# A change to a kernel

A Trainium2 kernel in raw Bass. Each change is traced through the code before it is run; then its result is given, and at the end why.

## The inputs

From the reference program:

~~~python
D_MODEL = 2048
BATCH = 1
SEQ = 512
DEPTH = 1
DEC_BATCH = 8
DEC_SEQ = 4
PAST_LEN = 4096
PAGE_SIZE = 128
D_MIX = D_MODEL
D_POOL = D_MIX // 2
POOL_WINDOWS = (2, 4, 8, 16)
POOL_GROUP = D_POOL // len(POOL_WINDOWS)
MAX_WIN = max(POOL_WINDOWS)
POOL_STATE = MAX_WIN - 1
D_SGU = D_MIX - D_POOL
SGU_HEADS = 8
SGU_HEAD_DIM = D_SGU // SGU_HEADS
CHUNK = 128
D_IN = D_POOL + 2 * D_SGU
MEM_LEN = 256
MEM_HEADS = 4
MEM_HEAD_DIM = D_MODEL // MEM_HEADS
PEER_HEADS = 8
PEER_N_KEYS = 128
PEER_N_EXPERTS = PEER_N_KEYS * PEER_N_KEYS
PEER_QUERY_DIM = 256
PEER_HALF = PEER_QUERY_DIM // 2
PEER_TOPK = 16
PEER_BLOCK = 128
ALPHA = (2.0 * DEPTH) ** 0.25
BETA = (8.0 * DEPTH) ** -0.25
LN_EPS = 1e-5
kernel_name = "hybrid_pool_sgu_peer_mem_decode_step"
_drawn_inputs = setup_inputs
def setup_inputs(seed: int = 0) -> dict:
    key = jax.random.key(seed)
    ks = jax.random.split(key, 32)
    def nrm(k, shape, scale=1.0):
        return jax.random.normal(k, shape, dtype=jnp.float32) * scale
    L, D = DEPTH, D_MODEL
    return {
        'x_prompt': nrm(ks[0], (BATCH, SEQ, D)),
        'x_sample': nrm(ks[1], (DEC_BATCH, DEC_SEQ, D)),
        'mem_prompt': nrm(ks[2], (BATCH, MEM_LEN, D)),
        'cache_pool': nrm(ks[3], (L, DEC_BATCH, POOL_STATE, D_POOL)),
        'cache_mem_k': nrm(ks[4], (L, DEC_BATCH, MEM_LEN, MEM_HEADS, MEM_HEAD_DIM)),
        'cache_mem_v': nrm(ks[5], (L, DEC_BATCH, MEM_LEN, MEM_HEADS, MEM_HEAD_DIM), BETA),
        'w_in': nrm(ks[6], (L, D, D_IN), D ** -0.5),
        'pool_w': nrm(ks[7], (L, len(POOL_WINDOWS), POOL_GROUP, POOL_GROUP), POOL_GROUP ** -0.5),
        'pool_scale': 1.0 + nrm(ks[8], (L, D_POOL), 0.02),
        'sgu_ln_g': 1.0 + nrm(ks[9], (L, D_SGU), 0.02),
        'sgu_ln_b': nrm(ks[10], (L, D_SGU), 0.02),
        'sgu_w': nrm(ks[11], (L, SGU_HEADS, CHUNK, CHUNK), CHUNK ** -0.5),
        'sgu_b': 1.0 + nrm(ks[12], (L, SGU_HEADS, CHUNK), 0.02),
        'w_out': nrm(ks[13], (L, D_MIX, D), BETA * D_MIX ** -0.5),
        'ln1_g': 1.0 + nrm(ks[14], (L, D), 0.02),
        'ln1_b': nrm(ks[15], (L, D), 0.02),
        'w_mq': nrm(ks[16], (L, D, D), D ** -0.5),
        'w_mk': nrm(ks[17], (L, D, D), D ** -0.5),
        'w_mv': nrm(ks[18], (L, D, D), BETA * D ** -0.5),
        'w_mo': nrm(ks[19], (L, D, D), BETA * D ** -0.5),
        'ln2_g': 1.0 + nrm(ks[20], (L, D), 0.02),
        'ln2_b': nrm(ks[21], (L, D), 0.02),
        'peer_wq': nrm(ks[22], (L, D, PEER_HEADS * PEER_QUERY_DIM), D ** -0.5),
        'peer_subkeys': nrm(ks[23], (L, 2, PEER_N_KEYS, PEER_HALF), PEER_HALF ** -0.5),
        'peer_u': nrm(ks[24], (L, PEER_N_EXPERTS, D), D ** -0.5),
        'peer_v': nrm(ks[25], (L, PEER_N_EXPERTS, D), BETA),
        'ln3_g': 1.0 + nrm(ks[26], (L, D), 0.02),
        'ln3_b': nrm(ks[27], (L, D), 0.02),
    }
def setup_inputs(seed=0):
    import zlib
    import numpy as np
    out = dict(_drawn_inputs(seed))
    spreads = {}
    factors = {'sgu_ln_g': 7.86,
     'sgu_ln_b': 8.426,
     'sgu_b': 2.792,
     'ln3_g': 24.166,
     'ln3_b': 23.602,
     'pool_scale': 3.002}
    for name, (base, spread) in spreads.items():
        noise = np.random.default_rng([zlib.crc32(name.encode()), seed]).standard_normal(out[name].shape)
        drawn = base * np.exp(spread * noise) if base else spread * noise
        out[name] = __import__('jax').numpy.asarray(drawn.astype(out[name].dtype))
    for name, factor in factors.items():
        out[name] = (out[name] * factor).astype(out[name].dtype)
    return out
~~~

## The kernel

This version passes the check below. Parts that the changes do not touch are left out, as marked.

~~~python
from contextlib import ExitStack
import concourse.bass as bass
from concourse import mybir
ALU = mybir.AluOpType
ACT = mybir.ActivationFunctionType
AX = mybir.AxisListType
F32 = mybir.dt.float32
FR = mybir.dt.float32r
U32 = mybir.dt.uint32
P = 128
D = 2048
KC = D // P
# ... lines 13 to 16 left out
T = SEQ + NS
# ... lines 18 to 22 left out
SH = 8
MEM = 256
MT = MEM // P
# ... lines 26 to 45 left out
MK0, MV0, V0, U0, A0, WO0, MQ0, MO0, WQ0, NPANEL = 0, 16, 32, 40, 48, 56, 72, 88, 104, 120
BASE = 16512
XB = KC * T * 4
H_HI, H_LO, Y_HI, Y_LO = (BASE + n * XB for n in range(4))
RAW = BASE + 4 * XB
W_HI = RAW + 2 * D * 4
W_LO = W_HI + 2 * D * 4
# ... lines 53 to 55 left out
def program(nc, a, o):
    ctx = ExitStack()
    with ctx:
# ... lines 59 to 71 left out
        raw = at("raw", RAW, [P, 2, KC, P])
        w_hi = at("w_hi", W_HI, [P, 2, KC, P], FR)
        w_lo = at("w_lo", W_LO, [P, 2, KC, P], FR)
# ... lines 75 to 100 left out
        streams = [(MK0, row_blocks(a["w_mk"][0]), 0, 16), (MV0, row_blocks(a["w_mv"][0]), 0, 16),
                   (V0, w_in, 16, 8), (U0, w_in, 8, 8), (A0, w_in, 0, 8),
                   (WO0, panels(a["w_out"][0]), 0, 16), (MQ0, panels(a["w_mq"][0]), 0, 16),
                   (MO0, panels(a["w_mo"][0]), 0, 16), (WQ0, panels(a["peer_wq"][0]), 0, 16)]
        raw_in = [sem("raw_in0"), sem("raw_in1")]
        hi_ready = sem("hi_ready")
        lo_ready = sem("lo_ready")
        panel_done = sem("panel_done")
# ... lines 109 to 141 left out
        def pe_panel(pe, u, x_hi, x_lo, first=False, n=T, middle=None):
            s = u[1]
            pe.wait_ge(lo_ready, u[0] + 1)
# ... lines 145 to 147 left out
            for k in range(KC):
                if middle is not None and k == KC // 2:
                    middle()
                for w, x in ((w_hi, x_hi), (w_hi, x_lo), (w_lo, x_hi)):
                    for b, t0, t1 in parts:
                        last = nc.tensor.matmul(pp[s][:, b, 0:t1 - t0], w[:, s, k, :], x[:, k, t0:t1],
                                                start=(k == 0 and w is w_hi and x is x_hi),
                                                stop=(k == KC - 1 and w is w_lo))
            last.then_inc(panel_done, 1)
        def act_split(act, u, first=False):
            s = u[1]
            act.wait_ge(raw_in[s], u[2])
            if not first:
                act.wait_ge(panel_done, u[0] - 1)
            nc.scalar.activation(w_hi[:, s], raw[:, s], ACT.Copy).then_inc(hi_ready, 1)
        def act_split_ahead(act, u):
            s = u % 2
            act.wait_ge(raw_in[s], num(u)[2])
            act.wait_ge(panel_done, u - 2 - s)
            nc.scalar.activation(wx_hi[s][:, :, :], raw[:, s], ACT.Copy).then_inc(hi_ready, 1)
        def dve_split_ahead(dve, u):
            s = u % 2
            dve.wait_ge(hi_ready, u + 1)
            nc.vector.tensor_tensor(wx_lo[s][:, :, :], raw[:, s], wx_hi[s][:, :, :].bitcast(F32),
                                    ALU.subtract).then_inc(lo_ready, 1)
        def dve_split(dve, u):
            s = u[1]
            dve.wait_ge(hi_ready, u[0] + 1)
            nc.vector.tensor_tensor(w_lo[:, s], raw[:, s], w_hi[:, s].bitcast(F32),
                                    ALU.subtract).then_inc(lo_ready, 1)
        def num(u):
            return (u, u % 2, 16 * (u // 2 + 1))
# ... lines 180 to 182 left out
        def pairs(eng, u0, n, body, skip_first=0, skip_last=0, issued=0):
            for c in range(issued, skip_first):
                body(num(u0 + c), c)
            if n - skip_first - skip_last >= 2:
                assert skip_first % 2 == 0
                with eng.Fori(skip_first // 2, (n - skip_last) // 2) as i:
                    for d in range(2):
                        body(in_loop(u0, i, d), i * 2 + d)
            for c in range(n - skip_last, n):
                body(num(u0 + c), c)
# ... lines 193 to 219 left out
        def dve_norm(dve, nm, buf, lo_out=None, hi=None, after=None):
            nm.wait(dve, "mu_out", 1)
            for c in range(nm.n):
                nc.vector.tensor_tensor(buf[:, c, :], buf[:, c, :], flat(mu[:, :, :]), ALU.subtract).then_inc(nsem["xc"], 1)
# ... lines 224 to 226 left out
        def dve_apply(dve, nm, buf, lo_out=None, hi=None, after=None, less=False):
            nm.wait(dve, "std", 1)
            nc.vector.reciprocal(rs[:, :, :], rs[:, :, :])
            dve.drain()
            for c in range(nm.n + 2):
                if c < nm.n:
                    if c >= 2:
                        nm.wait(dve, "ya", c - 1)
                    if less:
                        nc.vector.tensor_tensor(buf[:, c, :], buf[:, c, :], flat(mu[:, :, :]), ALU.subtract)
                        dve.drain()
                    nc.vector.tensor_tensor(yt[:, c % 2, :], buf[:, c, :], flat(rs[:, :, :]), ALU.mult)\
                        .then_inc(nsem["yt"], 1)
                if lo_out is not None and c >= 2:
                    k = c - 2
                    nm.wait(dve, "hi", k + 1)
                    nc.vector.tensor_tensor(lo_out[:, k, :], ya[:, k % nm.slots, :], hi[:, k, :].bitcast(F32),
                                            ALU.subtract).then_inc(nsem["used"], 1)
# ... lines 245 to 255 left out
        def act_summed(act, u0, nm, split):
# ... lines 257 to 265 left out
            pairs(act, u0, KC, body, skip_first=4)
# ... lines 267 to 273 left out
        def dve_less_shift(nm, c, buf=r):
            nc.vector.tensor_tensor(buf[:, c, :], buf[:, c, :], flat(mu[:, :, :]), ALU.subtract).then_inc(nsem["xc"], 1)
        def dve_variance(dve, nm):
# ... lines 277 to 279 left out
            dve.drain()
            for b in range(2):
                last = nc.vector.scalar_tensor_tensor(rs[:, b, :], pt[b][:, 0:HT], EPS, rs[:, b, :], ALU.add, ALU.subtract)
# ... lines 283 to 287 left out
        row_tiles = [(a["mem_prompt"][0, t * P:(t + 1) * P, :], P, mem_hi, mem_lo, t * P) for t in range(MT)] + \
# ... lines 289 to 291 left out
        def row_views(m, part):
            _, rn, hi, lo, t0 = row_tiles[m // NG]
# ... lines 294 to 301 left out
        st = at("st", Y_HI + SH * T * 4, [P, SH, T])
# ... lines 303 to 433 left out
        xr = at("xr", H_HI, [P, KC, T])[:, :, 0:S]
        xs_r = at("xs_r", H_LO, [P, KC, T])[:, :, 0:S]
        ident_r = at("ident_r", CST + 1024, [P, P], FR)
        eix = at("eix", TMP + 20288, [P, P], U32)
        gw0 = at("gw0", TMP + 20800, [P, P])
        eixs = at("eixs", TMP + 21312, [P, NS], U32)
        gws = at("gws", TMP + 21440, [P, NS])
        s_s = at("s_s", TMP + 21568, [P, NS])
        wrs = at("wrs", TMP + 21696, [P, NS])
        alpha_s = at("alpha_s", TMP + 21824, [P, 8])
        rst = at("rst", TMP + 21856, [P, 5, 8])
        est = at("est", CST + 512, [NS, P], U32)
        gst = at("gst", CST + 1024, [NS, P])
        s_0 = at("s_0", CST + 512, [P, P])
        wr0 = at("wr0", CST + 1024, [P, P])
        gbuf = [at(f"gbuf{n}", Y_HI + 8192 * n, [P, D]) for n in range(NG_BUF)]
        row_g, row_b = gbuf[0], gbuf[1]
        fold = [None, gbuf[2], gbuf[3], gbuf[4]]
        y_row = [gbuf[2], gbuf[3], gbuf[4]]
        junk = gbuf[5]
        xr_done, xr_out = sem("xr_done"), sem("xr_out")
        smp_in = sem("smp_in")
        gath_in = [sem(f"gath_in{n}") for n in range(NG_BUF)]
        step_done, s_ge = sem("step_done"), sem("s_ge")
        tail_in, folded, rt_done, row_ready = sem("tail_in"), sem("folded"), sem("rt_done"), sem("row_ready")
        ln_act, ln_dve, out_done = sem("ln_act"), sem("ln_dve"), sem("out_done")
        ACT_LN = {x: n + 1 for n, x in enumerate("sum0 sq0 std0 sum1 sq1 std1 sum2 sum3 sq2 std2 sum4 sq3 std3 sq4 std4".split())}
        DVE_LN = {x: n + 1 for n, x in enumerate("mean0 var0 mean1 var1 mean2 mean3 var2 mean4 var3 var4".split())}
        U_S, U_0, V_S, V_0 = 0, NS, NS + P, 2 * NS + P
        NSTEP = 2 * (NS + P)
        def gate_columns(eng, column):
            for ht in range(2 * ND):
                i0 = PICK // 2 + 2 * ht
                if ht == 0:
                    for i in range(2):
                        for d in range(2):
                            column(i0 + i, d, (ht, i, d))
                else:
                    with eng.Fori(0, 2) as i:
                        for d in range(2):
                            column(i + i0, d, (ht, i, d))
        def group(gate, g):
            ht, i, d = gate
            return i * 8 + (16 * ht + 4 * d + g), i * 32 + (16 * d + 4 * g)
        @block.sync
        def _(sp):
            def rows_load(n):
                src, rn = row_tiles[n][:2]
                if n >= 3 and row_slot[n] < 3:
                    sp.wait_ge(tr_done, NG * (n - 2 if n < 6 else 3))
                sp.dma_start(rows[0:rn, row_slot[n], :], src).then_inc(row_in[row_slot[n]], 16)
            def panel_load(view, c0):
                def load(u, c):
                    if not isinstance(u[0], int) or u[0] >= 2:
                        sp.wait_ge(lo_ready, u[0] - 1)
                    sp.dma_start(raw[:, u[1]], view[:, :, c + c0, :]).then_inc(raw_in[u[1]], 16)
                return load
            panel_load(streams[0][1], 0)(num(0), 0)
            for n in range(2):
                rows_load(n)
            panel_load(streams[0][1], 0)(num(1), 1)
# ... lines 495 to 505 stand in the diff
                    rows_load(len(row_tiles) - 1)
                    pairs(sp, u0, n, load, skip_first=2, issued=2)
                elif u0 == MO0:
                    sp.wait_ge(panel_done, MQ0 + 3)
                    for b in range(DB):
                        if b >= 2:
                            sp.wait_ge(kr_tr, AH * (b - 1))
                        sp.dma_start(kv[:, b % 2], a["cache_mem_k"][0, b].rearrange("(t p) h d -> p t (h d)", p=P))\
                            .then_inc(kv_in[b % 2], 16)
                        if b == 2:
                            sp.wait_ge(kt_stored, 16)
                            sp.wait_ge(nat_stored[1], 16)
                            for x in range(2):
                                sp.dma_start(ktp[x][:, :, :], k_scr[8 * x:8 * x + 8].rearrange("c p m -> p c m")).then_inc(kvp_in, 16)
                    for b in range(DB):
                        if b < 2:
                            sp.wait_ge(kr_tr, AH * (DB - 1 + b))
                        for m in range(MT):
                            if b >= 2:
                                sp.wait_ge(sv_done, MT * (b - 2) + m + 1)
                            sp.dma_start(kv[:, b % 2, m, :],
                                         a["cache_mem_v"][0, b, m * P:(m + 1) * P].rearrange("p h d -> p (h d)"))\
                                .then_inc(v_in[b % 2][m], 16)
                        if b == 1:
                            sp.wait_ge(ks_done, DB * AH)
                            sp.wait_ge(kvp_in, 32)
                            for x in range(2):
                                sp.dma_start(vp[x][:, :], o["v"][0, 0, x * P:(x + 1) * P].rearrange("p h d -> p (h d)"))\
                                    .then_inc(kvp_in, 16)
                    sp.wait_ge(sv_done, MT * DB)
                    for c in range(2):
                        load(num(u0 + c), c)
                    pairs(sp, u0, n, load, skip_first=2, issued=2)
                else:
                    pairs(sp, u0, n, load)
            uv = a["peer_ut"]
            vv = a["peer_v"][0].rearrange("(b p) (s d) -> s b p d", p=P, s=2)
            gv = g_scr.rearrange("h p (q i) t -> q p h i t", i=4)
            def u_load(i, d, h, free=None):
                if free is not None:
                    sp.wait_ge(t_lo, free)
                sp.dma_start(u_raw[:, d, h * HD:(h + 1) * HD], uv[i * 2 + d][:, h * HD:(h + 1) * HD])\
                    .then_inc(u_in[d][h], 16)
            def next_u(i, d, h):
                u_load(i + 1, d, h, i * 4 + (2 * d + h + 1))
            def s_store(i, d):
                sp.wait_ge(ge_done, i * 2 + (d + 1))
                sp.dma_start(s_scr[i * 2 + d], fg[:, d, :]).then_inc(f_stored[d], 16)
            def p_store(b):
                sp.wait_ge(gm_done, gated_count(b))
                sp.dma_start(p_scr[b // 4][:, b % 4, :], fs[:, b % 4, :]).then_inc(f_stored[b % 4], 16)
            def fours_part(x, q, k, n):
                for dst, i in ((g4, q),) + (((a4, k),) if k is not None else ()):
                    sp.dma_start(dst[x][:, 2 * n:2 * n + 2, :, :], gv[i][:, 2 * n:2 * n + 2]).then_inc(g4_in[x], 16)
            def v_load(s, b, d, free=None):
                if free is not None:
                    sp.wait_ge(lo_done, free)
                sp.dma_start(v_raw[:, d, :], vv[s, b]).then_inc(val_in[d], 16)
            def p_load(k, x, free=None):
                if free is not None:
                    sp.wait_ge(lo_done, free)
                sp.dma_start(p_f[x][:, :, :], p_scr[k]).then_inc(p_in[x], 16)
            for d in range(2):
                sp.wait_ge(lo_ready, NPANEL - 1 + d)
# ... lines 570 to 672 left out
        def _(pe):
            mm, turn = nc.tensor.matmul, nc.tensor.transpose
            pe.wait_ge(ident_ready, 3)
            def row_turns(n):
                pe.wait_ge(row_in[row_slot[n]], 16 * row_use[n])
                rn = row_tiles[n][1]
# ... lines 679 to 689 left out
            def memory_rows(st, k):
                u = 16 * st + k
                pe.wait_ge(lo_ready, u + 1)
                for bank in range(8):
                    m, g = bank // 4, bank % 4
                    if st == 1 and k == 0:
                        pe.wait_ge(evacuated, 2 * (bank + 1))
                    for x, w in ((mem_hi, w_hi), (mem_hi, w_lo), (mem_lo, w_hi)):
                        last = mm(kv_bank[bank], x[:, k, m * P:(m + 1) * P],
                                  w[:, u % 2, 4 * g:4 * g + 4, :].rearrange("p c n -> p (c n)"),
                                  start=(k == 0 and x is mem_hi and w is w_hi), stop=(k == KC - 1 and x is mem_lo))
                last.then_inc(panel_done, 1)
# ... lines 702 to 704 left out
            for st in range(2):
                for k in range(KC):
                    memory_rows(st, k)
            for n in range(MT, len(row_tiles)):
                row_turns(n)
            pe.wait_ge(evacuated, V0)
            for g in range(8):
                if g < 4:
                    pe.wait_ge(tr_free, NG * len(row_tiles) - 3 + g)
# ... lines 714 to 749 left out
            def behind_norm(u0, nm):
                pe.wait_ge(evacuated, u0)
                for k in range(KC):
                    nm.wait(pe, "used", k + 1)
                    for s in range(3):
                        if k == 0:
                            pe.wait_ge(lo_ready, u0 + s + 1)
                        hi, lo = ((w_hi[:, s, k, :], w_lo[:, s, k, :]) if s < 2 else (wx_hi[0][:, k, :], wx_lo[0][:, k, :]))
# ... lines 758 to 764 left out
                        if k == KC - 1:
                            last.then_inc(panel_done, 1)
            def fourth_panel(u0, ks):
                pe.wait_ge(lo_ready, u0 + 4)
# ... lines 769 to 773 left out
                if ks[-1] == KC - 1:
                    last.then_inc(panel_done, 1)
# ... lines 776 to 799 left out
            summed(V0, 8, h_hi, h_lo, vt, sgu_norm)
# ... lines 801 to 820 left out
            pairs(pe, U0, 8, lambda u, c: pe_panel(pe, u, h_hi, h_lo))
# ... lines 822 to 850 left out
            def out_part(s, ks, first=False, last=False):
                for k in ks:
                    for w, x in ((w_hi, y_hi), (w_hi, y_lo), (w_lo, y_hi)):
                        for b in range(2):
                            one = mm(pp[s][:, b, 0:HT], w[:, s, k, :], x[:, k, b * HT:(b + 1) * HT],
                                     start=(first and k == ks[0] and w is w_hi and x is y_hi),
                                     stop=(last and k == ks[-1] and w is w_lo))
                if last:
                    one.then_inc(panel_done, 1)
            pe.wait_ge(ysp_lo, SH)
            pe.wait_ge(lo_ready, WO0 + 1)
            pe.wait_ge(pp_lo, 4)
            out_part(0, list(range(8, 16)) + list(range(4)), first=True)
            pe.wait_ge(lo_ready, WO0 + 2)
# ... lines 865 to 875 left out
            pairs(pe, MQ0, 16, lambda u, c: pe_panel(pe, u, h_hi, h_lo), skip_first=4, issued=4)
# ... lines 877 to 1055 left out
                last.then_inc(ijt_done, 1)
            gate_columns(pe, column)
            with pe.Fori(PICK // 2 + 4 * ND, NK // 2) as i:
                for d in range(2):
                    column(i, d)
            pe.wait_ge(g_out, 16 * 2 * ND)
            def values(s, i, d):
                m = i * 4 + (s * NK + d)
                b = i * 4 + d if isinstance(i, int) else None
                pe.wait_ge(lo_done, i * 8 + 2 * (s * NK + d + 1))
                for c in range(8):
                    if b == 0 and s == 1:
                        pe.wait_ge(acc_done, c + 1)
                    elif b == 0 and c == 4:
                        pe.wait_ge(sc_out, 2 * PH)
                    elif b == 0 and c == 6:
                        pe.wait_ge(ge_done, NK)
                    for w, x in ((v_hi, p_hi), (v_hi, p_lo), (v_lo, p_hi)):
                        last = mm(acc_bank(c), w[:, d, c * P:(c + 1) * P], x[:, d, :],
                                  start=(b == 0 and w is v_hi and x is p_hi), stop=(b == NK - 1 and w is v_lo))
                    if b == NK - 1:
                        last.then_inc(vd_done, 1)
                if b != NK - 1:
                    last.then_inc(vm_done, 1)
            for s in range(2):
                for d in range(4):
                    values(s, 0, d)
                with pe.Fori(1, NK // 4 - 1) as i:
                    for d in range(4):
                        values(s, i, d)
                for d in range(4):
                    values(s, NK // 4 - 1, d)
            pe.wait_ge(acc_done, KC)
            for t in range(ND):
                banks = [pl[:, 0], pl[:, 1], pt[0], pt[1]] if t == 1 else [turn_bank(g) for g in range(4)]
                if t == 2:
                    pe.wait_ge(ln_act, ACT_LN["sum2"])
                for c in range(KC):
                    last = turn(banks[c // 4][:, c % 4 * P:(c % 4 + 1) * P], r[:, c, S + t * P:S + (t + 1) * P], ident[:, :])
                last.then_inc(rt_done, 1)
        @block.scalar
        def _(act):
            f = nc.scalar.activation
            def next_split(u):
                if isinstance(u[0], int):
                    act_split(act, num(u[0] + 1), first=u[0] + 1 < 2)
                else:
                    v = u[0] + 1
                    act_split(act, (v, 1 - u[1], u[2] + 16 * u[1]))
            def panel(use, split=True):
                def body(u, c):
                    if split:
                        next_split(u)
                    act.wait_ge(panel_done, u[0] + 1)
                    use(u, c)
                return body
            def rows_out(n):
                for m in range(n * NG, (n + 1) * NG):
                    act.wait_ge(tr_done, m + 1)
                    ps, hi = row_views(m, 0)
                    f(hi, ps, ACT.Copy).then_inc(tr_hi, 1)
            act_split(act, num(0), first=True)
# ... lines 1118 to 1124 stand in the diff
                        c0 = bank % 4 * 512 + half * MEM
                        f(kv_nat[st][:, bank // 4, c0:c0 + MEM], kv_bank[bank][:, half * MEM:(half + 1) * MEM], ACT.Copy)\
                            .then_inc(evacuated, 1)
            for n in range(MT, len(row_tiles)):
                rows_out(n)
            for g in range(8):
                act.wait_ge(kvt_done, g + 1)
                f(k_t[:, 2 * g:2 * g + 2, :], kv_bank[g % 4].rearrange("p (c m) -> p c m", c=2), ACT.Copy).then_inc(kvn_ready, 1)
            def vt_use(u, c):
                f(vt[:, c, :].rearrange("p (b t) -> p b t", b=2), pp[u[1]][:, :, 0:HT],
                  ACT.Gelu_apprx_tanh).then_inc(evacuated, 1)
            act.wait_ge(nat_stored[1], 16)
            pairs(act, V0, 8, panel(vt_use))
            act.wait_ge(nat_stored[0], 16)
            act.wait_ge(kt_stored, 16)
            act.wait_ge(const_in, 16 * 7)
            act_norm(act, sgu_norm, sln_g, sln_b, vt)
            def u_use(u, c):
                if not isinstance(u[0], int) or c >= 2:
                    act.wait_ge(y_ready, c - 1)
                f(ug[:, u[1], :].rearrange("p (b t) -> p b t", b=2), pp[u[1]][:, :, 0:HT],
                  ACT.Gelu_apprx_tanh).then_inc(evacuated, 1)
                act.wait_ge(y_ready, c + 1)
                f(y_hi[:, c + SH, :], yf[:, u[1], :], ACT.Copy).then_inc(ysp_hi, 1)
            act.wait_ge(st_ready, SH)
            pairs(act, U0, 8, panel(u_use), skip_first=2)
            def mixed_out(g):
                act.wait_ge(pm_done, g + 1)
                for c in range(2):
                    f(yp[:, c, 0:SEQ], pl[:, c, :], ACT.Copy, scale=pscale[:, 2 * g + c:2 * g + c + 1])
                    f(yp[:, c, SEQ:T], pt[0][:, c * NS:(c + 1) * NS], ACT.Copy,
                      scale=pscale[:, 2 * g + c:2 * g + c + 1]).then_inc(yp_ready, 1)
                for c in range(2):
                    act.wait_ge(yp_ready, 2 * g + c + 1)
                    f(y_hi[:, 2 * g + c, :], yp[:, c, :], ACT.Copy).then_inc(pp_hi, 1)
            act_split(act, num(A0 + 1))
            for g in range(4):
                for c in range(2):
                    act.wait_ge(panel_done, A0 + 2 * g + c + 1)
                    if g == 0 and c == 0:
                        act.wait_ge(ysp_lo, SH)
                    if g == 2:
                        act.wait_ge(pm_done, 1)
                    f(dp[g][:, c, :].rearrange("p (b t) -> p b t", b=2), pp[c][:, :, 0:HT], ACT.Copy)\
                        .then_inc(evacuated, 1)
                    act_split(act, num(A0 + 2 * g + c + 2))
                if g >= 1:
                    mixed_out(g - 1)
                act.wait_ge(at_done, g + 1)
                if g == 0:
                    act.wait_ge(pool_made, 4)
                else:
                    act.wait_ge(d_ready, g)
                    act.wait_ge(an_out, 16 * (DB + 1) * g)
                for c in range(2):
                    last = f(es[:, c, :, 1:16], pt[1][:, c * P:c * P + DB * STATE].rearrange("p (b s) -> p b s", b=DB), ACT.Copy)
                last.then_inc(es_ready, 1)
                f(an[:, :, :], pt[1][0:STATE + NS, 2 * P:4 * P].rearrange("p (c n) -> p c n", c=2), ACT.Copy).then_inc(an_ready, 1)
            mixed_out(3)
            def split_behind(u):
                if not (isinstance(u[0], int) and u[0] == WO0):
                    next_split(u)
# ... lines 1187 to 1193 left out
            for c, bank in enumerate((pp[0], pp[1], pl, pt2)):
                if c == 3:
                    act_split(act, num(MQ0 + 4))
                act.wait_ge(panel_done, MQ0 + c + 1)
                f(qt[:, c, :].rearrange("p (b t) -> p b t", b=2), two_banks(bank), ACT.Copy).then_inc(evacuated, 1)
            pairs(act, MQ0, 14, panel(q_use), skip_first=4, issued=4)
            panel(q_use)(num(MQ0 + 14), 14)
            panel(q_use, split=False)(num(MQ0 + 15), 15)
            for n in range(DB * AH):
# ... lines 1203 to 1205 left out
                else:
                    act.wait_ge(panel_done, MO0)
# ... lines 1208 to 1257 left out
            act_summed(act, MO0, norm2, next_split)
# ... lines 1259 to 1273 left out
            for c, (bank, q) in enumerate(((pp[0], q2[:, 0, :]), (pp[1], q2[:, 1, :]), (pl, q2x[:, :]))):
                act.wait_ge(panel_done, WQ0 + c + 1)
# ... lines 1276 to 1278 left out
            act.wait_ge(panel_done, WQ0 + 4)
# ... lines 1280 to 1285 left out
            act.wait_ge(panel_done, WQ0 + 5)
# ... lines 1287 to 1290 left out
            pairs(act, WQ0, 14, panel(wq_use), skip_first=6, issued=6)
# ... lines 1292 to 1303 left out
            def column(i, d, gate=None):
                first = isinstance(i, int) and i == 0 and d == 0
                for g in range(4):
                    if g % 2 == 0:
                        if first:
                            act.wait_ge(panel_done, NPANEL)
# ... lines 1310 to 1408 left out
                values(1, j)
            def row_sum(t, parts):
                for k, (src, c0, c1) in enumerate(parts):
                    dst = junk[0:src.shape[0], :] if t < 2 else y_row[t - 2][:, c0:c1]
                    if t < 2:
                        dst = dst.rearrange("p (c n) -> p c n", n=P)
                    last = f(dst, src, ACT.Copy, accum_out=rst[0:src.shape[0], t, k:k + 1])
                last.then_inc(ln_act, 1)
            def row_square(t, src):
                act.wait_ge(ln_dve, DVE_LN[f"mean{t}"])
                n = src.shape[0]
                dst = junk[0:n, :]
                if t < 2:
                    dst = dst.rearrange("p (c n) -> p c n", n=P)
                f(dst, src, ACT.Square, bias=rst[0:n, t, 3:4], accum_out=rst[0:n, t, 4:5]).then_inc(ln_act, 1)
            def row_std(t, n):
                act.wait_ge(ln_dve, DVE_LN[f"var{t}"])
                f(rst[0:n, t, 5:6], rst[0:n, t, 5:6], ACT.Sqrt).then_inc(ln_act, 1)
            for n in range(8):
                values(1, NK // 8 - 1, n, n + 1)
                if n == 0:
                    act.wait_ge(step_done, NSTEP)
                    row_sum(0, [(xr, 0, D)])
                elif n == 1:
                    row_square(0, xr)
                elif n == 2:
                    row_std(0, P)
                elif n == 4:
                    act.wait_ge(folded, 3)
                    row_sum(1, [(xs_r[0:NS], 0, D)])
                elif n == 5:
                    row_square(1, xs_r[0:NS])
            row_std(1, NS)
            def tile_sum(t):
                act.wait_ge(rt_done, t + 1)
                parts = [(pl[:, :, :].rearrange("p x n -> p (x n)"), 0, HD), (pt[0][:, :], HD, HD + 512),
                         (pt[1][:, :], HD + 512, D)] if t == 1 else \
                        [(pp[x][:, :, :].rearrange("p x n -> p (x n)"), x * HD, (x + 1) * HD) for x in range(2)]
                row_sum(2 + t, parts)
            def tile_norm(t):
                row_square(2 + t, y_row[t][:, :])
                row_std(2 + t, P)
            tile_sum(0)
            tile_sum(1)
            tile_norm(0)
            tile_sum(2)
            tile_norm(1)
            tile_norm(2)
        @block.vector
        def _(dve):
            tt, ts, stt, copy = (nc.vector.tensor_tensor, nc.vector.tensor_scalar,
                                 nc.vector.scalar_tensor_tensor, nc.vector.tensor_copy)
            def split_next(u):
                dve_split(dve, (u[0] + 1, 1 - u[1], None))
            dve.wait_ge(const_ready, 2)
            for w, n in enumerate(WINDOWS):
                ts(inv_n[:, w, :], cnt[:, :], float(n), None, ALU.min)
            dve.drain()
            nc.vector.reciprocal(inv_n[:, :, :], inv_n[:, :, :])
            def rows_lo_out(n):
                for m in range(n * NG, (n + 1) * NG):
                    dve.wait_ge(tr_hi, m + 1)
# ... lines 1471 to 1480 stand in the diff
            def gate_of_head(c):
                if 1 <= c <= SH:
                    h = c - 1
                    sgu_norm.wait(dve, "used", c)
                    if h >= 2:
                        dve.wait_ge(s_done, h - 1)
                    copy(vn[:, h % 2], pt[0][:, :].rearrange("p (t d) -> p t d", t=NT))
                    copy(vns[:, h, :], pt[1][0:NS, 0:P]).then_inc(vn_ready, 1)
                if c >= 2:
                    h = c - 2
                    dve.wait_ge(s_done, h + 1)
                    tt(st[:, h, 0:SEQ].rearrange("p (t i) -> p t i", t=NT),
                       pp[h % 2][:, 0, :].rearrange("p (t i) -> p t i", t=NT),
                       sgu_bias[:, h:h + 1, :].to_broadcast([P, NT, P]), ALU.add)
                    tt(st[:, h, SEQ:T].rearrange("p (b i) -> p b i", b=DB),
                       pp[h % 2][:, 1, 0:NS].rearrange("p (b i) -> p b i", b=DB),
                       sgu_bias[:, h:h + 1, 0:DS].to_broadcast([P, DB, DS]), ALU.add).then_inc(st_ready, 1)
            dve.wait_ge(side_in, 32)
            dve_norm(dve, sgu_norm, vt, after=gate_of_head)
            def u_use(u, c):
                split_next(u)
                dve.wait_ge(evacuated, u[0] + 1)
                if not isinstance(u[0], int) or c >= 2:
                    dve.wait_ge(ysp_hi, c - 1)
                tt(yf[:, u[1], :], ug[:, u[1], :], st[:, c, :], ALU.mult).then_inc(y_ready, 1)
                dve.wait_ge(ysp_hi, c + 1)
                tt(y_lo[:, c + SH, :], yf[:, u[1], :], y_hi[:, c + SH, :].bitcast(F32), ALU.subtract).then_inc(ysp_lo, 1)
            dve.drain()
            pairs(dve, U0, 8, u_use, skip_first=2)
            def mixed_lo(g):
                for c in range(2):
                    dve.wait_ge(pp_hi, 2 * g + c + 1)
                    if g == 3 and c == 1:
                        dve.wait_ge(pm_done, 4)
                    tt(y_lo[:, 2 * g + c, :], yp[:, c, :], y_hi[:, 2 * g + c, :].bitcast(F32), ALU.subtract)\
                        .then_inc(pp_lo, 1)
            dve_split(dve, num(A0 + 1))
            for g, w in enumerate(WINDOWS):
                for c in range(2):
                    dve_split(dve, num(A0 + 2 * g + c + 2))
                if g >= 1:
                    mixed_lo(g - 1)
                d_g = dp[g]
                dve.wait_ge(ep_ready, g + 1)
                dve.wait_ge(es_ready, g + 1)
                src, srcs = ep, es
                step, n = 1, 0
                while step < w:
                    dst, dsts = ((fa, fas), (fb, fbs))[n % 2]
                    lo = 2 * step - 1
                    tt(dst[:, :, lo:], src[:, :, lo:], src[:, :, lo - step:16 + SEQ - step], ALU.add)
                    tt(dsts[:, :, :, lo:], srcs[:, :, :, lo:], srcs[:, :, :, lo - step:20 - step], ALU.add)
                    dve.drain()
                    src, srcs, step, n = dst, dsts, 2 * step, n + 1
                for c in range(2):
                    stt(d_g[:, c, SEQ:T].rearrange("p (b s) -> p b s", b=DB), srcs[:, c, :, 16:20], 1.0 / w,
                        es[:, c, :, 16:20], ALU.mult, ALU.subtract)
                stt(d_g[:, :, 16:SEQ], src[:, :, 32:], 1.0 / w, ep[:, :, 32:], ALU.mult, ALU.subtract)
                tt(d_g[:, :, 0:16], src[:, :, 16:32], inv_n[:, g:g + 1, :].to_broadcast([P, 2, 16]), ALU.mult)
                dve.drain()
                tt(d_g[:, :, 0:16], d_g[:, :, 0:16], ep[:, :, 16:32], ALU.subtract).then_inc(d_ready, 1)
            mixed_lo(3)
            def residual(nm, u, c):
                if not (isinstance(u[0], int) and u[0] == WO0):
                    split_next(u)
                dve.wait_ge(panel_done, u[0] + 1)
                tt(yt[:, u[1], :], h_hi[:, c, :].bitcast(F32), h_lo[:, c, :].bitcast(F32), ALU.add)
                dve.drain()
                stt(r[:, c, :].rearrange("p (b t) -> p b t", b=2), yt[:, u[1], :].rearrange("p (b t) -> p b t", b=2),
                    ALPHA, pp[u[1]][:, :, 0:HT], ALU.mult, ALU.add).then_inc(evacuated, 1)
                dve.drain()
# ... lines 1552 to 1556 left out
            def residual_norm(u0, nm):
                pairs(dve, u0, KC, lambda u, c: residual(nm, u, c), skip_first=2)
                dve_split(dve, num(u0 + KC + 1))
# ... lines 1560 to 1563 left out
            dve.drain()
            residual_norm(WO0, norm1)
            pairs(dve, MQ0, 14, lambda u, c: split_next(u), skip_first=4, issued=3)
            split_next(num(MQ0 + 14))
            def query_window(b):
# ... lines 1569 to 1572 left out
                copy(qs[:, b % 2, :, 0, DS * b:DS * (b + 1)], q_b)
                dve.drain()
                tt(qs[:, b % 2, :, 1, DS * b:DS * (b + 1)], q_b, qs[:, b % 2, :, 0, DS * b:DS * (b + 1)].bitcast(F32),
                   ALU.subtract).then_inc(window_ready, 1)
            dve.wait_ge(pool_made, 6)
            tt(fold2[:, :], ident[0:2 * NS, 0:NS], ident[0:2 * NS, NS:2 * NS], ALU.add)
# ... lines 1579 to 1581 left out
            for n in range(DB * AH):
# ... lines 1583 to 1587 left out
                tt(kr_lo[n % 3][:, :, :], (pt2, pl)[n % 2][:, :, :].rearrange("p x (c m) -> p (x c) m", c=2),
                   kr_hi[n % 3][:, :, :].bitcast(F32), ALU.subtract).then_inc(kr_d, 1)
            dve.wait_ge(folded_two, 1)
            nc.vector.tensor_reduce(smx[:, 0, :], pl[0:NS, :, :].rearrange("p x (y m) -> p (x y) m", y=2), AX.X, ALU.max)
            dve.drain()
            ts(smx[:, 1, :], smx[:, 0, :], -ASCALE, None, ALU.mult).then_inc(ss_max, 1)
            def sample_norm():
                dve.wait_ge(ss_exp, AH)
                nc.vector.reciprocal(smx[:, 3, :], smx[:, 2, :])
                dve.drain()
                tt(ssm[:, :, :], ssm[:, :, :], smx[:, 3, :].rearrange("p (h m) -> p h m", m=1).to_broadcast([NS, AH, MEM]),
                   ALU.mult).then_inc(ss_p, 1)
            def prob_window(u):
# ... lines 1601 to 1605 left out
                copy(pw2[:, m, :, 0, DS * b:DS * (b + 1)], p_b)
                dve.drain()
                tt(pw2[:, m, :, 1, DS * b:DS * (b + 1)], p_b, pw2[:, m, :, 0, DS * b:DS * (b + 1)].bitcast(F32),
                   ALU.subtract).then_inc(window_ready, 1)
            def value_lo(u):
                dve.wait_ge(vs_h, u + 1)
                b, m = u // MT, u % MT
                tt(vs_lo[:, b % 2, m, :], kv[:, b % 2, m, :], vs_hi[:, m, :].bitcast(F32), ALU.subtract).then_inc(vs_l, 1)
            def prompt_max(n):
# ... lines 1615 to 1618 left out
                dve.drain()
                ts(pst[:, n % 2, 1, :], pst[:, n % 2, 0, :], -ASCALE, None, ALU.mult).then_inc(ps_max, 1)
            def prompt_norm(n):
                dve.wait_ge(ps_exp, 2 * (n + 1))
                nc.vector.reciprocal(pst[:, n % 2, 3, :], pst[:, n % 2, 2, :])
                dve.drain()
                tt(pr[n % 2][:, :, :], pr[n % 2][:, :, :],
# ... lines 1626 to 1643 left out
            copy(v_two[:, HD:D].rearrange("p (x n) -> p x n", x=2), pl[0:2 * NS, :, :]).then_inc(two_ready, 1)
            for c in range(KC):
                dve.wait_ge(po_hi, c + 1)
                tt(y_lo[:, c, 0:SEQ], pl[:, c % 2, :], y_hi[:, c, 0:SEQ].bitcast(F32), ALU.subtract).then_inc(po_lo, 1)
                if c == 10:
                    dve_split(dve, num(MO0))
                if c == 1:
                    dve.wait_ge(so_hi, 1)
                    tt(y_lo[:, :, SEQ:T], pp[1][:, 1, :].rearrange("p (c t) -> p c t", c=KC), y_hi[:, :, SEQ:T].bitcast(F32),
                       ALU.subtract).then_inc(so_lo, 1)
# ... lines 1654 to 1656 left out
            def top16(vals, spare, best, where, between=lambda: None):
                for t in range(NT1):
                    mx(best[:, t, 0:8], vals[:, t, :])
                dve.drain()
# ... lines 1661 to 1665 left out
                dve.drain()
# ... lines 1667 to 1669 left out
                dve.drain()
# ... lines 1671 to 1674 left out
            def pick(h):
# ... lines 1676 to 1679 left out
                dve.drain()
                nc.vector.tensor_single_scalar(ab_u[:, 0], fi[:, :, :], 4, ALU.logical_shift_right)
                nc.vector.tensor_single_scalar(ab_u[:, 1], fi[:, :, :], 15, ALU.bitwise_and)
                dve.drain()
                copy(ab_f[:, :], ab_u[:, :]).then_inc(fin_ready, 1)
                next_rows()
                dve.drain()
# ... lines 1687 to 1689 left out
                tt(eq[:, :, :, :, :].rearrange("p x t k y -> p (x t k) y"),
# ... lines 1691 to 1693 left out
            def half_list(c, between=lambda: None):
# ... lines 1695 to 1697 left out
                dve.drain()
                copy(sif[:, h, p], si[:, h, p]).then_inc(sif_ready, 1)
            def rows_lo(i, d, h):
                dve.wait_ge(t_hi, i * 4 + (2 * d + h + 1))
                tt(ut_lo[:, d, 8 * h:8 * h + 8, :], u_raw[:, d, h * HD:(h + 1) * HD].rearrange("p (c i) -> p c i", c=8),
                   ut_hi[:, d, 8 * h:8 * h + 8, :].bitcast(F32), ALU.subtract).then_inc(t_lo, 1)
# ... lines 1704 to 1710 left out
            for c in range(3):
                split_next(num(WQ0 + 3 + c))
                half_list(c)
            half_list(3)
            for c in range(6, 2 * PH - 1):
                split_next(num(WQ0 + c))
# ... lines 1717 to 1726 left out
            dve.drain()
            gw4 = gw[:, :, :].rearrange("p t (h k) -> p (t h) k", k=TOPK)
            copy(sums[:, 0, :], gw4[:, :, 0:1].rearrange("p n k -> p (n k)"))
            dve.drain()
            tt(gw4, gw4, sums[:, 0, :].rearrange("p (n k) -> p n k", k=1).to_broadcast([P, 40, TOPK]), ALU.subtract)\
                .then_inc(g_sub, 1)
            eq4 = eq[:, :, :, :, :].rearrange("p x t k y -> p (x t) k y")
            tt(eq4, eq4, sif[:, PH - 1].rearrange("p x t (k y) -> p (x t) k y", k=1).to_broadcast([P, 2 * NT1, TOPK, TOPK]),
               ALU.mult)
            for w in (8, 4, 2):
                dve.drain()
                tt(eq4[:, :, :, 0:w], eq4[:, :, :, 0:w], eq4[:, :, :, w:2 * w], ALU.add)
            dve.drain()
            tt(ij[:, :, :, (PH - 1) * TOPK:PH * TOPK].rearrange("p x t k -> p (x t) k"),
# ... lines 1741 to 1743 left out
            dve.drain()
            nc.vector.reciprocal(sums[:, 1, :], sums[:, 0, :])
            dve.drain()
            tt(gw4, gw4, sums[:, 1, :].rearrange("p (n k) -> p n k", k=1).to_broadcast([P, 40, TOPK]), ALU.mult)
            next_rows(4, 2 * (PICK + 1))
            dve.wait_ge(xr_done, 8)
            dve.drain()
            copy(gw0[:, :], gw[:, 0, :])
            copy(gst[:, :], gw[0:NS, NT, :])
            stt(eix[:, :], ij[:, 0, 0, :], float(NK), ij[:, 1, 0, :], ALU.mult, ALU.add)
            stt(est[:, :], ij[0:NS, 0, NT, :], float(NK), ij[0:NS, 1, NT, :], ALU.mult, ALU.add).then_inc(gw_ready, 1)
            copy(sums[:, 0, 0:1], sums[:, 1, 0:1]).then_inc(gw_ready, 1)
            dve.wait_ge(ijt_out, 3)
            def one_hot(n):
# ... lines 1758 to 1763 left out
                tt(oh[:, s, 1, :, :], k_all, of(0), ALU.is_equal)
                tt(oh[:, s, 0, :, :], k_all, of(1), ALU.is_equal)
                dve.drain()
                tt(oh[:, s, 1, :, :], oh[:, s, 1, :, :], of(2), ALU.mult).then_inc(oh_ready, 1)
# ... lines 1768 to 1775 left out
            def step():
                n = done[0]
                done[0] += 1
                if n == V_S:
                    dve.wait_ge(s_ge, 1)
                    dve.wait_ge(iota_ready, 5)
                    tt(wrs[:, :], wrs[:, :], gws[:, :], ALU.mult)
                    ts(xs_r, xs_r, alpha_s[:, 0:1], None, ALU.mult)
                    dve.drain()
                elif n == V_0:
                    dve.wait_ge(s_ge, 2)
                    tt(wr0[:, :], wr0[:, :], gw0[:, :], ALU.mult)
                    ts(xr, xr, ALPHA, None, ALU.mult)
                    dve.drain()
# ... lines 1790 to 1799 left out
            def gated(b):
# ... lines 1801 to 1804 left out
                tt(by_half, by_half, g4[k % 2][:, :, b % 4, :], ALU.mult).then_inc(gm_done, 1)
            def ahead_gated(q):
# ... lines 1807 to 1810 left out
                tt(by_half, by_half, a4[k % 2][:, :, q % 4, :], ALU.mult).then_inc(gm_done, 1)
            def v_split(m):
                dve.wait_ge(hi_done, 2 * m + 1)
                tt(v_lo[:, m % 4, :], v_raw[:, m % 4, :], v_hi[:, m % 4, :].bitcast(F32), ALU.subtract).then_inc(lo_done, 1)
            def p_split(m):
                dve.wait_ge(hi_done, 2 * m + 2)
                tt(p_lo[:, m % 4, :], p_f[m // 4 % 2][:, m % 4, :], p_hi[:, m % 4, :].bitcast(F32), ALU.subtract).then_inc(lo_done, 1)
# ... lines 1818 to 1843 left out
            def mean_of(t, n, parts):
                dve.wait_ge(ln_act, ACT_LN[f"sum{t}"])
                x = rst[0:n, t]
                for k in range(1, parts):
                    tt(x[:, 0:1], x[:, 0:1], x[:, k:k + 1], ALU.add)
                    dve.drain()
# ... lines 1850 to 1858 left out
            def row_bias(t, n, x, bias):
                dve.drain()
# ... lines 1861 to 1866 left out
            def add_fold(k):
# ... lines 1868 to 1870 left out
                tt(xs_r[0:NS], xs_r[0:NS], by_chunk(fold[k][0:NS, :]), ALU.add).then_inc(folded, 1)
# ... lines 1872 to 1891 left out
            for m in range(2, 2 * NK):
# ... lines 1893 to 1899 left out
                if 4 <= m < 4 + KC:
                    tt(r[:, m - 4, S:S + N], h_hi[:, m - 4, S:S + N].bitcast(F32), h_lo[:, m - 4, S:S + N].bitcast(F32),
# ... lines 1902 to 1919 left out
        def _(pool):
# ... lines 1921 to 1985 left out
            pool.wait_ge(panel_done, MO0)
            g.memset(qs[:, :, :, :, :].bitcast(F32), 0.0).then_inc(pool_made, 1)
            g.memset(pw2[:, :, :, :, :].bitcast(F32), 0.0).then_inc(pool_made, 1)
            pool.wait_ge(panel_done, WQ0)
# ... lines 1990 to 2084 left out
~~~

## The check

Each version is built for the chip and then run in the instruction-level simulator with its race detector on. The run must end, and the outputs must be finite and agree with the reference within bounds. A version can fail by a data race, a semaphore race, a deadlock, NaN or inf, wrong values, a read of memory that it has not written, or a refusal by the build. The simulator fills memory that was never written with NaN and refuses most reads of bytes that still belong to an earlier tile.

## Change 1, to the kernel above

~~~diff
--- before.py
+++ after.py
@@ -495,11 +495,10 @@
             for u0, view, c0, n in streams:
                 load = panel_load(view, c0)
                 if u0 == MK0:
-                    for c in range(2, 6):
+                    for c in range(2, n):
                         load(num(u0 + c), c)
-                    for m in range(2, len(row_tiles) - 1):
-                        rows_load(m)
-                    pairs(sp, u0, n, load, skip_first=6, issued=6)
+                        if c % 3 == 1:
+                            rows_load(2 + (c - 4) // 3)
                 elif u0 == V0:
                     for c in range(2):
                         load(num(u0 + c), c)
@@ -1118,7 +1117,7 @@
             for n in range(MT):
                 rows_out(n)
             for st in range(2):
-                pairs(act, 16 * st, 16, lambda u, c: next_split(u), skip_first=2 if st == 0 else 0)
+                pairs(act, 16 * st, 16, lambda u, c: next_split(u), skip_first=2, issued=st)
                 act.wait_ge(panel_done, 16 * (st + 1))
                 for bank in range(8):
                     for half in range(2):
@@ -1471,10 +1470,16 @@
                     ps, hi = row_views(m, 0)
                     _, lo = row_views(m, 1)
                     tt(lo, ps, hi.bitcast(F32), ALU.subtract).then_inc(tr_free, 1)
+            dve_split(dve, num(0))
             for n in range(MT):
                 rows_lo_out(n)
-            dve_split(dve, num(0))
-            pairs(dve, 0, V0, lambda u, c: split_next(u))
+            pairs(dve, MK0, 16, lambda u, c: split_next(u))
+            dve.wait_ge(raw_in[1], num(MV0 + 1)[2])
+            dve.wait_ge(panel_done, MV0)
+            copy(w_hi[:, 1], raw[:, 1]).then_inc(hi_ready, 1)
+            dve.drain()
+            tt(w_lo[:, 1], raw[:, 1], w_hi[:, 1].bitcast(F32), ALU.subtract).then_inc(lo_ready, 1)
+            pairs(dve, MV0, 16, lambda u, c: split_next(u), skip_first=2, issued=1)
             for n in range(MT, len(row_tiles)):
                 rows_lo_out(n)
             pairs(dve, V0, 8, lambda u, c: split_next(u))
~~~

### Trace

1. The hunks, in order.
   - SP, `MK0` stream: loads 2..15 are written out in Python, and `rows_load(2 + (c - 4) // 3)` runs where `c % 3 == 1`. It touches `raw`, `raw_in`, `rows`, `row_in`, `lo_ready`, `tr_done`.
   - ACT: for `st == 1` the `pairs` call gets `skip_first=2, issued=1`. It touches `w_hi`, `hi_ready`, `panel_done`.
   - DVE: `dve_split(dve, num(0))` moves before the row tiles; the 32-trip `pairs` becomes 16 trips, then a hand-written split of panel 17, then `pairs` with `skip_first=2, issued=1`. It touches `raw[:, 1]`, `w_hi[:, 1]`, `w_lo`, `hi_ready`, `lo_ready`.

2. SP row indices. In `range(2, 16)` the values with `c % 3 == 1` are 4, 7, 10, 13, giving rows 2, 3, 4, 5. The removed loop ran `range(2, len(row_tiles) - 1)`. The list has MT = 2 memory tiles and more on left-out lines. SEQ = 512 gives four prompt tiles and NS one sample tile, so 7 in all and the removed loop was 2..5. The printed `else 3` for n = 6 and the last tile's load in `V0` agree with that. No row is lost or loaded twice.

3. SP panel counts. Loads 0 and 1 precede, 2..15 follow, and `MV0` goes through the `else` branch from 16. Load c waits `lo_ready >= c - 1`, so load 2 waits 1, load 9 waits 8, load 15 waits 14. That is the panel two earlier, the last user of the same `raw` slot. Counts match.

4. Can a row load's wait stop SP? `rows_load(3)` may wait `tr_done >= NG` and `rows_load(4)` 2·NG. These are the memory tiles, needed before panel 0 is multiplied. `rows_load(5)` would wait 3·NG if `row_slot[5] < 3`, and row 2 is turned by PE only after both `memory_rows` loops. The `row_slot` line is left out. The old order put this same wait before loads 6..15, without which PE cannot reach row 2, so a wait there would already hang; in the new order more panels precede it. Each of these waits now stands later in SP's queue with more work already supplied, so no new cycle arises. Row 2's data is first read after panel 31, and the read waits `row_in`.

5. ACT panels. `act_split(act, num(0))` comes first, then `st = 0` runs c = 0..15 and splits panels 1..16. For `st = 1`, `range(1, 2)` runs c = 1 with u = 17, which splits 18; `Fori(1, 8)` covers u = 18..31 and splits 19..32. Panel 17 alone is dropped. In the loop, u = 18 has slot 0 and `u[2]` = 160, so panel 19 waits `raw_in[1] >= 160`, which is ten loads of slot 1: right.

6. DVE panels. Panel 0, then `pairs(MK0, 16)` gives 1..16, the hand-written block 17, then c = 1 gives 18 and `Fori(1, 8)` gives 19..32. All 33 `lo_ready` increments come from DVE in panel order, so PE's `lo_ready >= u + 1` keeps its meaning.

7. Data under the hand-written split. `raw_in[1] >= num(17)[2]` is 16·(8+1) = 144: panels 1, 3, ..., 17 are nine loads, so the bytes have landed. Load 19 into that slot waits `lo_ready >= 18`, raised only by the subtract, behind the drained copy. So `raw[:, 1]` cannot be overwritten early.

8. `w_hi[:, 1]`. Its last PE reader is panel 15; `panel_done >= 16` covers it. ACT's earlier write for panel 15 was met through `hi_ready >= 16`. The next writer, ACT for panel 19, waits `panel_done >= 18`, which needs panel 17 finished, hence `lo_ready >= 18`, hence the copy and subtract. `w_lo[:, 1]` is guarded by the same `panel_done >= 16`. Closed both ways.

9. Copy then subtract on one engine. The Trainium skill's VectorE page warns that program order does not make a same-engine read-after-write safe. Here `dve.drain()` stands between them, and the PSUM page says a drain waits for the engine to go fully idle. The copy goes from fp32 SBUF to the float32r view of equal shape [P, 16, 128]; the same kind of write followed by the same bitcast subtract is made for `qs`. Legal, and the high part is rounded on writing.

10. `hi_ready` now has two incrementers. Is a wrong increment able to satisfy a wait? Before the copy, ACT has made 17 (panels 0..16), and DVE has waited for 17. ACT's panel 18 waits `panel_done >= 17`, which does not depend on panel 17, so DVE's increment and ACT's next one can come in either order, reaching 18 and 19.

11. Who waits at 18? The hand-written block does not wait on `hi_ready`; it uses the drain. The next wait is DVE's `hi_ready >= 19` for panel 18. By then DVE's own increment has been made, as the copy was drained. The other 18 must be ACT's, in queue order 0..16 and 18. So 19 means panel 18 is split, whichever came last. ACT's panel 19 may add one more beforehand, but only behind panel 18. For panel 19 the wait is 20 and needs ACT's 19th increment. Could ACT's panel 18 disturb the earlier wait for 17? It needs panel 16 multiplied, hence `lo_ready >= 17`, raised after that wait. Every visible wait is met by one definite set of increments. A detector that demands a fixed order between the two increments themselves remains the doubt.

12. Cycles around panel 17. DVE's copy needs panel 15 done and load 17, which waits `lo_ready >= 16`: both earlier. ACT evacuates after `panel_done >= 16`; PE's panel 16 waits `evacuated` up to 16 and `lo_ready >= 17`, both supplied without panel 17. Panel 17 then needs DVE only. No ring.

13. Moving `dve_split(num(0))` ahead of `rows_lo_out`. It waits `hi_ready >= 1`, which ACT raises before `rows_out`, after SP's first load. DVE therefore still arrives at `tr_hi` and frees the turn banks. Any placement of `rows` against `w_lo` stands in left-out lines; the printed code gives `w_lo` its own range after `W_HI`.

14. PSUM: no bank's reader or writer changes. Evacuation still makes 16 increments per `st`, so `evacuated >= V0` is 32.

15. Weighing. Panel counts, slots and waits agree. The riskiest new access is DVE's write of `w_hi[:, 1]`, closed by `dve.wait_ge(panel_done, MV0)` before it and `lo_ready` after it. The unordered pair of `hi_ready` increments is the remaining doubt, closed by DVE's own drained copy before its wait for 19. The forecast is a pass, with a semaphore race as the chief alternative.

Verdict before the run: it passes the check (chance of passing: 73 in 100).

### Result

The version passed the check.

## Why change 1 passed

A near version failed with a semaphore race:

~~~text
SemaphoreRace: Activation (I-10977) increments semaphore 102:hi_ready from 18 to 19 and is not ordered after DVE (I-13622)'s wait for it >= 18, which can be met by DVE (I-13620) (incremented it to 18) and also by this update: on hardware the wait may pass after either.
~~~

From that version to this one:

~~~diff
--- before.py
+++ after.py
@@ -496,9 +496,8 @@
                 load = panel_load(view, c0)
                 if u0 == MK0:
-                    for c in range(2, 6):
+                    for c in range(2, n):
                         load(num(u0 + c), c)
-                    for m in range(2, len(row_tiles) - 1):
-                        rows_load(m)
-                    pairs(sp, u0, n, load, skip_first=6, issued=6)
+                        if c % 3 == 1:
+                            rows_load(2 + (c - 4) // 3)
                 elif u0 == V0:
                     for c in range(2):
@@ -1479,5 +1478,6 @@
             dve.wait_ge(panel_done, MV0)
             copy(w_hi[:, 1], raw[:, 1]).then_inc(hi_ready, 1)
-            dve_split(dve, num(MV0 + 1))
+            dve.drain()
+            tt(w_lo[:, 1], raw[:, 1], w_hi[:, 1].bitcast(F32), ALU.subtract).then_inc(lo_ready, 1)
             pairs(dve, MV0, 16, lambda u, c: split_next(u), skip_first=2, issued=1)
             for n in range(MT, len(row_tiles)):
~~~

The easiest place to break was the new second incrementer of `hi_ready`. Before the hand-written block the count is 17, for panels 0 to 16. Then DVE's `copy(w_hi[:, 1], raw[:, 1]).then_inc(hi_ready, 1)` and ACT's split of panel 18, held by `raw_in[0] >= 160` and `panel_done >= 17`, neither of which depends on the copy, can increment in either order.

In the near version, `dve_split(dve, num(MV0 + 1))` followed the copy and waited for `hi_ready >= 18`. The message says DVE I-13620 met that wait, and that ACT I-10977's update, 18 to 19 in that run, could meet it too. By the counts these are the copy, DVE's only increment of `hi_ready` there, and ACT's 18th increment, the panel 18 split. If ACT came first, the wait could pass with the copy unfinished, and the subtract could read stale `w_hi`; that order was not run.

`dve.drain()` takes the wait's place; the SP lines that also differ only reorder loads and touch no `hi_ready`. The Trainium skill's PSUM page says a drain waits until the engine is fully idle, so the subtract needs no count. The next wait, `hi_ready >= 19` for panel 18, needs DVE's increment and ACT's 18 for panels 0 to 16 and 18, in either order. ACT's panel 19 waits `panel_done >= 18`, which needs the subtract's `lo_ready`.

The deciding rule comes from the message: a wait must not be satisfiable by either of two unordered increments.

On a chip. No chip run of this version is shown, and a pass in the simulator leaves that open.

The trace in hindsight. The forecast was right. Steps 10 and 11 decided it: ACT's increment for panel 18 and DVE's own can swap, and no printed wait asks for 18. Step 9 gave the drain that makes such a wait needless.

Recounted: 144 is nine loads, 160 is ten, `lo_ready` reaches 33 over panels 0 to 32, and evacuation gives 2 × 16 = 32.

The result settles the doubt in steps 11 and 15: the checker accepts two unordered increments when the wait needs both. Step 4 got round the left-out `row_slot` by comparing with the old order; step 2 rested on the left-out part of `row_tiles`, and step 13 partly on unprinted buffer placements.

To carry over. When part of one engine's work moves to another and both then increment the same semaphore, list every wait at the counts where their increments can swap. A wait that only one of them should meet needs another ordering, such as a drain where the producer and the reader share one engine.
